# A change to a kernel

A Trainium2 kernel in Tile for eight cores. Each change is traced through the code before it is run; then its result is given, and at the end why.

## The inputs

From the reference program:

~~~python
D_MODEL = 1024
BATCH = 1
SEQ = 2048
DEPTH = 1
CTX_LEN = 256
GRID_W = 64
HG_HEADS = 8
HG_HEAD_DIM = 128
HG_WIDTH = HG_HEADS * HG_HEAD_DIM
CONV_GROUPS = 8
CONV_WIDTH = 1024
CONV_K = 3
MIX_WIDTH = HG_WIDTH + CONV_WIDTH
HG_COLS = 5 * HG_WIDTH
CONV_COLS = 4 * CONV_WIDTH
IN_COLS = HG_COLS + CONV_COLS
CHUNK = 64
EPS = 1e-6
kernel_name = 'hymba_hgrn2_shortconv_prefix_dit'
_drawn_inputs = setup_float32
def setup_float32(seed: int = 0) -> dict:
    key = jax.random.key(0)
    ks = jax.random.split(key, 13)
    f32 = jnp.float32
    x = jax.random.normal(ks[0], (BATCH, SEQ, D_MODEL), f32)
    c = jax.random.normal(ks[1], (BATCH, D_MODEL), f32)
    ctx = jax.random.normal(ks[2], (BATCH, CTX_LEN, D_MODEL), f32)
    c_ctx = jax.random.normal(ks[3], (D_MODEL,), f32)
    norm_w = 1.0 + 0.02 * jax.random.normal(ks[4], (DEPTH, D_MODEL), f32)
    w_ada = 0.5 * D_MODEL ** -0.5 * jax.random.normal(ks[5], (DEPTH, D_MODEL, 3 * D_MODEL), f32)
    b_ada = 0.02 * jax.random.normal(ks[6], (DEPTH, 3 * D_MODEL), f32)
    w_in = D_MODEL ** -0.5 * jax.random.normal(ks[7], (DEPTH, D_MODEL, IN_COLS), f32)
    hg_lb_logits = 0.1 * jax.random.normal(ks[8], (2, DEPTH + 1, HG_WIDTH), f32)
    hg_onorm_w = 1.0 + 0.02 * jax.random.normal(ks[9], (DEPTH, HG_HEAD_DIM), f32)
    conv_w = CONV_K ** -0.5 * jax.random.normal(ks[10], (DEPTH, CONV_K, CONV_WIDTH), f32)
    w_out = MIX_WIDTH ** -0.5 * jax.random.normal(ks[11], (DEPTH, MIX_WIDTH, D_MODEL), f32)
    final_norm_w = 1.0 + 0.02 * jax.random.normal(ks[12], (D_MODEL,), f32)
    return {'x': x, 'c': c, 'ctx': ctx, 'c_ctx': c_ctx, 'norm_w': norm_w, 'w_ada': w_ada,
            'b_ada': b_ada, 'w_in': w_in, 'hg_lb_logits': hg_lb_logits, 'hg_onorm_w': hg_onorm_w,
            'conv_w': conv_w, 'w_out': w_out, 'final_norm_w': final_norm_w}
def setup_float32(seed=0):
    import zlib
    import numpy as np
    out = dict(_drawn_inputs(seed))
    spreads = {}
    factors = {'ctx': 64.0,
     'c_ctx': 64.0,
     'norm_w': 6.53,
     'b_ada': 2.905,
     'hg_lb_logits': 33.684,
     'hg_onorm_w': 64.0,
     'final_norm_w': 8.357}
    for name, (base, spread) in spreads.items():
        noise = np.random.default_rng([zlib.crc32(name.encode()), seed]).standard_normal(out[name].shape)
        drawn = base * np.exp(spread * noise) if base else spread * noise
        out[name] = __import__('jax').numpy.asarray(drawn.astype(out[name].dtype))
    for name, factor in factors.items():
        out[name] = (out[name] * factor).astype(out[name].dtype)
    return out
def setup_inputs():
    return {k: jnp.asarray(v).astype(jnp.bfloat16) for k, v in setup_float32(0).items()}
~~~

## The kernel

This version passes the check below. Lines that stand in the diff are not repeated here, as marked.

~~~python
from concourse import mybir
import concourse.bass as bass
from concourse.masks import make_identity
from concourse.libnrt import (
    PhysicalAddress,
    get_dma_mask_from_physical,
    logical_to_physical_core_id,
)
BF = mybir.dt.bfloat16
F32 = mybir.dt.float32
I32 = mybir.dt.int32
U16 = mybir.dt.uint16
A = mybir.AluOpType
AF = mybir.ActivationFunctionType
EPS = 1e-6
MESH = ("core_a", "core_b", "hbm")
GROUPS = [list(range(8))]
def input_shard_spec():
    return {
        "w_ada": (None, None, MESH),
        "b_ada": (None, MESH),
        "hg_lb_logits": (None, None, MESH),
        "conv_w": (None, None, MESH),
    }
def kernel(tc, ins, outs):
    nc = tc.nc
    out = outs[0]
    V, G, S, PE, SY = nc.vector, nc.gpsimd, nc.scalar, nc.tensor, nc.sync
    pid = SY.partition_id()
# ... lines 30 to 67 stand in the diff
        identf = cst.tile([128, 128], F32, name="identf")
        V.tensor_copy(out=identf[:], in_=ident[:])
        ones = cst.tile([128, 128], BF, name="ones")
        V.memset(ones[:], 1.0)
        onesf = cst.tile([128, 128], F32, name="onesf")
        V.memset(onesf[:], 1.0)
        epst = cst.tile([128, 1], F32, name="epst")
        V.memset(epst[:], EPS)
        mhalf = cst.tile([128, 4], F32, name="mhalf")
        V.memset(mhalf[:], -0.5)
        ip = cst.tile([128, 32], I32, name="ip")
        it = cst.tile([128, 32], I32, name="it")
        G.iota(ip[:], pattern=[[0, 32]], base=0, channel_multiplier=1)
        G.iota(it[:], pattern=[[1, 32]], base=0, channel_multiplier=0)
        V.tensor_scalar(out=ip[:], in0=ip[:], scalar1=31, scalar2=None, op0=A.bitwise_and)
        V.tensor_tensor(out=ip[:], in0=ip[:], in1=it[:], op=A.bitwise_xor)
# ... lines 84 to 96 stand in the diff
                          rhs=sc[:, :, k], start=(k == 0), stop=(k == 7))
        ada1 = cst.tile([128, 3, 2], F32, name="ada1")
# ... lines 99 to 109 stand in the diff
        for v in range(2):
            V.scalar_tensor_tensor(out=gs[:, v, :], in0=adav[:, v, 8:16], scalar=1.0,
                                   in1=cols[:, 16:24], op0=A.add, op1=A.mult)
            V.tensor_copy(out=sh[:, v, :], in_=adav[:, v, 0:8])
        fa = cst.tile([128, 2], F32, name="fa")
        fb = cst.tile([128, 2], F32, name="fb")
        nfb = cst.tile([128, 2], F32, name="nfb")
        dl = cst.tile([128, 2], F32, name="dl")
        lg = cols[:, 24:28].rearrange("p (a b) -> p a b", b=2)
        V.tensor_tensor(out=dl[:], in0=lg[:, :, 0], in1=lg[:, :, 1], op=A.subtract)
        S.activation(out=dl[:], in_=dl[:], func=AF.Tanh, scale=0.5)
# ... lines 121 to 158 stand in the diff
        for h in range(3):
            n = NCH[h]
            T.append([cst.tile([128, 2, 128 >> l, n], F32, name=f"T{h}{l}", tag=f"T{n}_{l}", bufs=2 if l == 7 else 1) for l in range(8)])
            th.append([T[h][0][:, d] for d in range(2)])
            T16.append([cst.tile([128, 2, 128 >> l, n], BF, name=f"Tb{h}{l}", tag=f"Tb{n}_{l}") for l in range(7)])
            K.append(cst.tile([128, 2, 128, n], BF, name=f"K{h}"))
            VT.append(cst.tile([128, n, 128], BF, name=f"VT{h}"))
# ... lines 166 to 187 stand in the diff
            for d in range(2):
                V.tensor_scalar(out=T16[h][0][:, d], in0=th[h][d], scalar1=fb[:, d:d + 1],
                                scalar2=fa[:, d:d + 1], op0=A.mult, op1=A.add)
                V.tensor_scalar(out=K[h][:, d], in0=th[h][d], scalar1=nfb[:, d:d + 1],
                                scalar2=fb[:, d:d + 1], op0=A.mult, op1=A.add)
                G.tensor_scalar(out=th[h][d], in0=th[h][d], scalar1=fb[:, d:d + 1],
                                scalar2=fa[:, d:d + 1], op0=A.mult, op1=A.add)
            for l in range(7):
                src = T[h][l][:].rearrange("p d (b e) c -> p (d b) e c", e=2)
                G.tensor_tensor(out=T[h][l + 1][:].rearrange("p d b c -> p (d b) c"),
                                in0=src[:, :, 0, :], in1=src[:, :, 1, :], op=A.mult)
                if l < 6:
                    G.tensor_copy(out=T16[h][l + 1][:], in_=T[h][l + 1][:])
        def scale_blocks(h, l, arr, d, e):
            n, c = NCH[h], 1 << l
            x = arr[:, :, :, :].rearrange("p m (b e i) c -> p m b e i c", e=2, i=c)
            t = T16[h][l][:].rearrange("p d (b e) c -> p d b e c", e=2)
            dT, dA = d
            nb = 64 >> l
            a = x[:, dA, :, e]
            V.tensor_tensor(out=a, in0=a,
                            in1=t[:, dT, :, 1 - e, :].unsqueeze(2).broadcast_to([128, nb, c, n]), op=A.mult)
        def update(h, l):
            scale_blocks(h, l, K[h], (0, 0), 0)
            scale_blocks(h, l, K[h], (1, 1), 1)
            if h < 2:
                scale_blocks(h, l, Q[h], (0, 1), 1)
                scale_blocks(h, l, Q[h], (1, 0), 0)
        def interleaved(arr, l, j, ch):
            c = 1 << l
            full = arr[:]
            pstride = full.ap[0][0]
            off = full.offset + (32 * j) * 8 + ch
            return bass.AP(full.tensor, off, [[pstride, 128], [2 * c * 8, 16 // c], [128 * 8 + c * 8, 2], [8, c]])
# ... lines 222 to 228 stand in the diff
                            [[full.ap[0][0], 128], [2 * c * 8, 64 // c], [128 * 8 + c * 8, 2], [1, 8 * c]]))
            return x
        At = []
        def intra(h):
# ... lines 233 to 241 stand in the diff
                    PE.matmul(ps[b, 32 * ch:32 * ch + 32], lhsT=kd[:, b, ch], rhs=q[h][:, b, ch],
                              start=True, stop=True, tile_position=(0, 32 * j))
            S.activation(out=D[:].rearrange("p c t -> p (c t)"), in_=ps[:, 0:256], func=AF.Copy)
# ... lines 245 to 251 stand in the diff
                        PE.matmul(ps[32 * j:32 * j + 32, 32 * ch:32 * ch + 32], lhsT=x[:, 32 * j:32 * j + 32, ch],
                                  rhs=interleaved(Q[h], l, j, ch), start=True, stop=True, tile_position=(0, 32 * j))
                V.copy_predicated(out=D[:], mask=masks[:, l, :].unsqueeze(1).broadcast_to([128, 8, 32]),
                                  data=ps[:, 0:256].rearrange("p (c t) -> p c t", t=32))
                update(h, l)
# ... lines 257 to 263 stand in the diff
                    o = slice(32 * (j ^ 1), 32 * (j ^ 1) + 32)
                    PE.matmul(ps[b, 32 * ch:32 * ch + 32], lhsT=K[h][:, j & 1, b, ch], rhs=Q[h][:, (j & 1) ^ 1, o, ch],
                              start=True, stop=True, tile_position=(0, 32 * j))
            for j in range(4):
                b = slice(32 * j, 32 * j + 32)
# ... lines 269 to 275 stand in the diff
                    e = j // 2
                    o = slice(64 * (1 - e), 64 * (1 - e) + 64)
                    PE.matmul(ps[b, 64 * ch:64 * ch + 64], lhsT=K[h][:, e, b, ch], rhs=Q[h][:, 1 - e, o, ch],
                              start=True, stop=True, tile_position=(0, 32 * j))
            for e in range(2):
                b = slice(64 * e, 64 * e + 64)
                o = slice(64 * (1 - e), 64 * (1 - e) + 64)
                S.activation(out=at[b, :, o], in_=ps[b, :].rearrange("p (c t) -> p c t", t=64), func=AF.Copy)
            update(h, 6)
        KT = [cst.tile([128, 2, n, 128], BF, name=f"KT{h}", tag=f"KT{n}", bufs=1 if n == 2 else 2) for h, n in enumerate(NCH)]
# ... lines 286 to 350 stand in the diff
            a = [wk.tile([128, 8, 64], BF, name=f"cva{t}", tag=f"cva{t}", bufs=1) for t in range(3)]
            for t in range(3):
# ... lines 353 to 463 stand in the diff
~~~

## The check

Each version is built for the chip and then run in the instruction-level simulator with its race detector on. The run must end, and the outputs must be finite and agree with the reference within bounds. A version can fail by a data race, a semaphore race, a deadlock, NaN or inf, wrong values, a read of memory that it has not written, or a refusal by the build. The simulator fills memory that was never written with NaN and refuses most reads of bytes that still belong to an earlier tile. Tile gives a tile its slot at its first write; tiles of one tag take their slots in the order in which the code first writes them, while other ready work may be reordered; a deadlock over slots is found when the kernel is built. The race detector takes semaphore waits and drains, with what follows from them, as order. Queue order serves between TensorE's matmuls and transposes, except in the row-tile case below; on another engine it does not order a compute instruction's write after an earlier compute instruction's read, whatever the distance. It also counts as data races, when nothing orders them, two engines on one PSUM bank and 32-partition quadrant, reads included; two matmuls from different row tiles of one tiling mode into one bank and quadrant; and two Pool instructions in which different Q7 cores both read or both write the same 16 partitions, the cores being counted from each operand's start partition. A wait on an engine's compute instruction covers its earlier compute instructions. Most reads of SBUF or PSUM bytes last written under another tensor's name are refused, padding included.

## Change 1, to the kernel above

~~~diff
--- before.py
+++ after.py
@@ -30,38 +30,35 @@
     with (
         tc.sbuf_pool(name="cst", bufs=1) as cst,
         tc.sbuf_pool(name="wk", bufs=1) as wk,
-        tc.psum_pool(name="psum", bufs=8) as pp,
+        tc.psum_pool(name="psum", bufs=2) as pp,
     ):
-        def bank(dt=F32, n=512):
-            return pp.tile([128, n], dt, name="ps", tag="ps")
+        def bank(tag, name, dt=F32, n=512):
+            return pp.tile([128, n], dt, name=name, tag=tag)
         rows = cst.tile([35, 128], BF, name="rows")
-        def rowload(lo, n, src):
-            SY.dma_start(out=rows[lo:lo + n, :], in_=src)
-        rowload(0, 8, ins["c"][0].rearrange("(k p) -> k p", p=128))
-        rowload(8, 8, ins["c_ctx"][:].rearrange("(k p) -> k p", p=128))
-        rowload(32, 3, ins["b_ada"][0].rearrange("(k p) -> k p", p=128))
-        rowload(16, 8, ins["norm_w"][0].rearrange("(k p) -> k p", p=128))
-        rowload(24, 4, ins["hg_lb_logits"][:, :, :].rearrange("a b p -> (a b) p"))
-        rowload(28, 3, ins["conv_w"][0])
-        rowload(31, 1, ins["hg_onorm_w"][:, :])
-        wada = cst.tile([128, 8, 384], BF, name="wada", tag="ycv")
+        S.dma_start(out=rows[0:8, :], in_=ins["c"][0].rearrange("(k p) -> k p", p=128))
+        SY.dma_start(out=rows[8:16, :], in_=ins["c_ctx"][:].rearrange("(k p) -> k p", p=128))
+        wada = cst.tile([128, 8, 384], BF, name="wada", tag="ycv0")
         S.dma_start(out=wada[:], in_=ins["w_ada"][0].rearrange("(k p) c -> p k c", p=128))
-        xg = [cst.tile([128, 4, 1024], BF, name=f"xg{g}", tag="xg", bufs=4) for g in range(5)]
+        SY.dma_start(out=rows[32:35, :], in_=ins["b_ada"][0].rearrange("(k p) -> k p", p=128))
+        G.dma_start(out=rows[16:24, :], in_=ins["norm_w"][0].rearrange("(k p) -> k p", p=128))
+        G.dma_start(out=rows[24:28, :], in_=ins["hg_lb_logits"][:, :, :].rearrange("a b p -> (a b) p"))
+        G.dma_start(out=rows[28:31, :], in_=ins["conv_w"][0])
+        G.dma_start(out=rows[31:32, :], in_=ins["hg_onorm_w"][:, :])
+        xo = [cst.tile([128, 1024], BF, name=f"xo{h}") for h in range(2)]
+        xc = cst.tile([32, 1024], BF, name="xc", tag="xc")
+        for h in range(2):
+            for gg in range(2):
+                SY.dma_start(out=xo[h][64 * gg:64 * gg + 64, :],
+                             in_=ins["x"][0, bass.ds(pid * 64 + 512 * (2 * h + gg), 64), :])
+        SY.dma_start(out=xc[:], in_=ins["ctx"][0, bass.ds(pid * 32, 32), :])
         W = [cst.tile([128, 8, 128], BF, name=f"W{j}", tag=f"W{j}") for j in range(9)]
         wv = ins["w_in"][0].rearrange("(k p) (j c) -> p j k c", p=128, j=9)
-        def load_x(g):
-            for i in range(4 * g, min(4 * g + 4, 18)):
-                src = ins["x"][0, i * 128:(i + 1) * 128, :] if i < 16 else \
-                    ins["ctx"][0, (i - 16) * 128:(i - 15) * 128, :]
-                SY.dma_start(out=xg[g][:, i % 4, :], in_=src)
-        def load_w(j):
+        wo = [None] + [cst.tile([128, 4, 1024], BF, name=f"wo{q_}") for q_ in range(1, 4)]
+        def load_w(j, after=None):
+            if after is not None:
+                V.tensor_copy(out=W[j][0:1, 0, 0:1], in_=after)
             SY.dma_start(out=W[j][:], in_=wv[:, j, :, bass.ds(pid * 128, 128)])
-        load_x(0)
-        for j in (2, 3, 0, 1):
-            load_w(j)
-        for g in range(1, 5):
-            load_x(g)
-        for j in (6, 5, 7, 8, 4):
+        for j in (2, 3):
             load_w(j)
         ident = cst.tile([128, 128], BF, name="ident")
         make_identity(nc, ident[:])
@@ -84,13 +81,13 @@
         masks = cst.tile([128, 5, 32], U16, name="masks")
         for l in range(5):
             V.tensor_scalar(out=masks[:, l, :], in0=ip[:], scalar1=float(1 << l), scalar2=None, op0=A.is_ge)
-        pcol = bank(BF, 1024)
+        pcol = bank("tp", "pcol", BF, 1024)
         PE.transpose(pcol[:, 0:35], rows[:, :], ident[0:35, 0:35])
         cols = cst.tile([128, 35], F32, name="cols")
         V.tensor_copy(out=cols[:], in_=pcol[:, 0:35])
         sc = cst.tile([128, 2, 8], BF, name="sc")
         S.activation(out=sc[:].rearrange("p a k -> p (a k)"), in_=pcol[:, 0:16], func=AF.Silu)
-        pada = bank()
+        pada = bank("tp", "pada")
         for b in range(3):
             for k in range(8):
                 PE.matmul(pada[:, 2 * b:2 * b + 2], lhsT=wada[:, k, b * 128:(b + 1) * 128],
@@ -99,11 +96,12 @@
         ada = cst.tile([128, 8, 6], F32, name="ada")
         V.tensor_tensor(out=ada1[:], in0=pada[:, 0:6].rearrange("p (b v) -> p b v", b=3),
                         in1=cols[:, 32:35].unsqueeze(2).broadcast_to([128, 3, 2]), op=A.add)
-        with tc.collective(replica_groups=GROUPS, shared_outs=[ada[:]], sems=1) as cc:
-            (rs,) = cc.sems
-            inc = cc.remote_dma_broadcast_einops(
-                ada[:], ada1[:].rearrange("p b v -> p (b v)"), remote_sem=rs, repeat="R p f -> S p R f")
-            cc.wait_inc(rs, inc, acquire=[ada[:]])
+        hT = [cst.tile([128, 8, 512 if g < 4 else 256], BF, name=f"hT{g}", tag=f"hT{g}") for g in range(5)]
+        acc = tc.collective(replica_groups=GROUPS, shared_outs=[ada[:]] + [t[:] for t in hT], sems=6)
+        cc = acc.__enter__()
+        inc = cc.remote_dma_broadcast_einops(
+            ada[:], ada1[:].rearrange("p b v -> p (b v)"), remote_sem=cc.sems[5], repeat="R p f -> S p R f")
+        cc.wait_inc(cc.sems[5], inc, acquire=[ada[:]])
         adav = ada[:].rearrange("p r (b v) -> p v (r b)", v=2)
         gs = cst.tile([128, 2, 8], F32, name="gs")
         sh = cst.tile([128, 2, 8], F32, name="sh")
@@ -121,38 +119,51 @@
         V.tensor_scalar(out=fb[:], in0=dl[:], scalar1=-0.25, scalar2=0.25, op0=A.mult, op1=A.add)
         V.tensor_scalar(out=nfb[:], in0=dl[:], scalar1=0.25, scalar2=-0.25, op0=A.mult, op1=A.add)
         V.tensor_scalar(out=fa[:], in0=dl[:], scalar1=0.25, scalar2=0.75, op0=A.mult, op1=A.add)
-        hT = cst.tile([128, 8, 2304], BF, name="hT", tag="hT")
-        ssq = cst.tile([128, 20], F32, name="ssq")
-        rr = cst.tile([128, 20], F32, name="rr")
+        ssq = cst.tile([128, 3], F32, name="ssq")
+        rr = cst.tile([128, 3], F32, name="rr")
         junk = cst.tile([128, 1024], BF, name="junk")
-        def prep(g):
-            n = 4 if g < 4 else 2
-            v = 0 if g < 4 else 1
-            for i in range(4 * g, 4 * g + n):
-                S.activation(out=junk[:], in_=xg[g][:, i % 4, :], func=AF.Square, accum_out=ssq[:, i:i + 1])
-            sl = slice(4 * g, 4 * g + n)
-            G.tensor_scalar(out=rr[:, sl], in0=ssq[:, sl], scalar1=1.0 / 1024, scalar2=EPS, op0=A.mult, op1=A.add)
-            G.tensor_tensor(out=rr[:, sl], in0=rr[:, sl], in1=mhalf[:, 0:n], op=A.pow)
-            dg = wk.tile([128, 4, 128], BF, name="dg", tag="dg", bufs=2)
-            for i in range(n):
-                V.tensor_scalar(out=dg[:, i, :], in0=ident[:], scalar1=rr[:, 4 * g + i:4 * g + i + 1],
-                                scalar2=None, op0=A.mult)
+        hs = [cst.tile([128, 2, 8, 64], BF, name=f"hs{h}", tag=f"hs{h}") for h in range(2)] + [cst.tile([128, 8, 32], BF, name="hs2")]
+        def stats(h):
+            n = 128 if h < 2 else 32
+            x = (xo + [xc])[h]
+            S.activation(out=junk[0:n, :], in_=x[:], func=AF.Square, accum_out=ssq[0:n, h:h + 1])
+            sl = slice(h, h + 1)
+            G.tensor_scalar(out=rr[0:n, sl], in0=ssq[0:n, sl], scalar1=1.0 / 1024, scalar2=EPS, op0=A.mult, op1=A.add)
+            G.tensor_tensor(out=rr[0:n, sl], in0=rr[0:n, sl], in1=mhalf[0:n, 0:1], op=A.pow)
+            dg = wk.tile([128, 128], BF, name="dg", tag="dg", bufs=2)
+            V.tensor_scalar(out=dg[0:n, 0:n], in0=ident[0:n, 0:n], scalar1=rr[0:n, sl], scalar2=None, op0=A.mult)
+            pts = []
+            for b in range(2):
+                pt = bank("pj" if h == 0 else "cj" if h == 1 else "tp", f"pt{h}b{b}")
+                for k in range(4):
+                    PE.matmul(pt[:, k * n:(k + 1) * n], lhsT=x[:, (4 * b + k) * 128:(4 * b + k + 1) * 128],
+                              rhs=dg[0:n, 0:n], start=True, stop=True)
+                pts.append(pt)
+            return pts
+        def evac(h, pts):
+            n, v = (128, 0) if h < 2 else (32, 1)
             for k in range(8):
-                pt = bank()
-                for i in range(n):
-                    PE.matmul(pt[:, i * 128:(i + 1) * 128], lhsT=xg[g][:, i, k * 128:(k + 1) * 128],
-                              rhs=dg[:, i, :], start=True, stop=True)
-                o = hT[:, k, 512 * g:512 * g + 128 * n]
+                i = pts[k // 4][:, (k % 4) * n:(k % 4 + 1) * n]
+                if h < 2:
+                    i = i.rearrange("p (g t) -> p g t", g=2)
+                    o = hs[h][:, :, k, :]
+                else:
+                    o = hs[h][:, k, :]
                 if k % 2 == 0:
-                    V.tensor_scalar(out=o, in0=pt[:, 0:128 * n], scalar1=gs[:, v, k:k + 1],
+                    V.tensor_scalar(out=o, in0=i, scalar1=gs[:, v, k:k + 1],
                                     scalar2=sh[:, v, k:k + 1], op0=A.mult, op1=A.add)
                 else:
-                    S.activation(out=o, in_=pt[:, 0:128 * n], func=AF.Identity,
-                                 scale=gs[:, v, k:k + 1], bias=sh[:, v, k:k + 1])
-        def proj(j, t0, n):
-            ps = bank()
+                    S.activation(out=o, in_=i, func=AF.Identity, scale=gs[:, v, k:k + 1], bias=sh[:, v, k:k + 1])
+        def share(g):
+            src = hs[g // 2][:, g % 2] if g < 4 else hs[2][:]
+            return cc.remote_dma_broadcast_einops(hT[g][:], src, remote_sem=cc.sems[g], repeat="R p k t -> S p k (R t)")
+        def arrive(g, inc):
+            cc.wait_inc(cc.sems[g], inc, acquire=[hT[g][:]])
+        def proj(j, g, tag):
+            n = 512 if g < 4 else 256
+            ps = bank(tag, f"pj{j}g{g}")
             for k in range(8):
-                PE.matmul(ps[:, 0:n], lhsT=W[j][:, k, :], rhs=hT[:, k, t0:t0 + n], start=(k == 0), stop=(k == 7))
+                PE.matmul(ps[:, 0:n], lhsT=W[j][:, k, :], rhs=hT[g][:, k, :], start=(k == 0), stop=(k == 7))
             return ps
         NCH = (8, 8, 2)
         th, T, T16, K, Q, q, VT = [], [], [], [], [], [], []
@@ -166,22 +177,25 @@
             if h < 2:
                 Q.append(cst.tile([128, 2, 128, n], BF, name=f"Q{h}"))
                 q.append(cst.tile([128, 128, n], BF, name=f"q{h}", tag="q", bufs=2))
-        def hproj(g):
-            h, c0 = (g // 2, 4 * (g % 2)) if g < 4 else (2, 0)
-            n = 4 if g < 4 else 2
-            t0 = 512 * g
+        def place(g):
+            return (g // 2, 4 * (g % 2), 4) if g < 4 else (2, 0, 2)
+        def zproj(g):
+            h, c0, n = place(g)
             for d in range(2):
-                ps = proj(2 + d, t0, 128 * n)
+                ps = proj(2 + d, g, "pj")
                 S.activation(out=th[h][d][:, :, c0:c0 + n].rearrange("p t c -> p c t"),
                              in_=ps[:, 0:128 * n].rearrange("p (c t) -> p c t", t=128), func=AF.Tanh, scale=0.5)
-            if g < 4:
-                ps = proj(0, t0, 512)
-                S.activation(out=q[h][:, :, c0:c0 + n].rearrange("p t c -> p c t"),
-                             in_=ps[:].rearrange("p (c t) -> p c t", t=128), func=AF.Copy)
-            ps = bank()
+        def qproj(g):
+            h, c0, n = place(g)
+            ps = proj(0, g, "pj")
+            S.activation(out=q[h][:, :, c0:c0 + n].rearrange("p t c -> p c t"),
+                         in_=ps[:].rearrange("p (c t) -> p c t", t=128), func=AF.Copy)
+        def vproj(g):
+            h, c0, n = place(g)
+            ps = bank("pj", f"pj1g{g}")
             for i in range(n):
                 for k in range(8):
-                    PE.matmul(ps[:, i * 128:(i + 1) * 128], lhsT=hT[:, k, t0 + 128 * i:t0 + 128 * i + 128],
+                    PE.matmul(ps[:, i * 128:(i + 1) * 128], lhsT=hT[g][:, k, 128 * i:128 * i + 128],
                               rhs=W[1][:, k, :], start=(k == 0), stop=(k == 7))
             S.activation(out=VT[h][:, c0:c0 + n, :].rearrange("p c v -> p (c v)"), in_=ps[:, 0:128 * n], func=AF.Copy)
         def fprep(h):
@@ -222,7 +236,7 @@
         def merged(arr, l):
             c = 1 << l
             full = arr[:]
-            x = wk.tile([128, 128, 8], BF, name="X", tag="X", bufs=1)
+            x = cst.tile([128, 128, 8], BF, name="X", tag="hs0")
             V.tensor_copy(
                 out=x[:].rearrange("p (b e i) c -> p b e (i c)", e=2, i=c),
                 in_=bass.AP(full.tensor, full.offset,
@@ -233,9 +247,9 @@
             At.append(cst.tile([128, 8, 128], BF, name=f"At{h}"))
             at = At[h]
             D = wk.tile([128, 8, 32], BF, name="D", tag="D", bufs=2)
-            kd = wk.tile([128, 128, 8], BF, name="kd", tag="kd", bufs=1)
+            kd = cst.tile([128, 128, 8], BF, name="kd", tag="xc")
             V.tensor_tensor(out=kd[:], in0=K[h][:, 0], in1=K[h][:, 1], op=A.add)
-            ps = bank()
+            ps = bank("lv", f"lvd{h}")
             for ch in range(8):
                 for j in range(4):
                     b = slice(32 * j, 32 * j + 32)
@@ -245,7 +259,7 @@
             V.tensor_tensor(out=Q[h][:, 1], in0=q[h][:], in1=T16[h][0][:, 0], op=A.mult)
             V.tensor_tensor(out=Q[h][:, 0], in0=q[h][:], in1=T16[h][0][:, 1], op=A.mult)
             for l in range(5):
-                ps = bank()
+                ps = bank("lv", f"lv{l}h{h}")
                 x = merged(K[h], l)
                 for ch in range(8):
                     for j in range(4):
@@ -257,7 +271,7 @@
             for j in range(4):
                 b = slice(32 * j, 32 * j + 32)
                 V.tensor_copy(out=at[b, :, b], in_=D[b, :, :])
-            ps = bank()
+            ps = bank("lv", f"lv5h{h}")
             for ch in range(8):
                 for j in range(4):
                     b = slice(32 * j, 32 * j + 32)
@@ -269,7 +283,7 @@
                 o = slice(32 * (j ^ 1), 32 * (j ^ 1) + 32)
                 S.activation(out=at[b, :, o], in_=ps[b, 0:256].rearrange("p (c t) -> p c t", t=32), func=AF.Copy)
             update(h, 5)
-            ps = bank()
+            ps = bank("lv", f"lv6h{h}")
             for ch in range(8):
                 for j in range(4):
                     b = slice(32 * j, 32 * j + 32)
@@ -286,65 +300,75 @@
         def ktrans(h):
             n = NCH[h]
             for d in range(2):
-                ps = bank(BF, 1024)
+                ps = bank("tp", f"kt{h}{d}", BF, 1024)
                 for ch in range(n):
                     PE.transpose(ps[:, ch * 128:(ch + 1) * 128], K[h][:, d, :, ch], ident[:])
                 S.activation(out=KT[h][:, d].rearrange("p c k -> p (c k)"), in_=ps[:, 0:128 * n], func=AF.Copy)
-        St = [cst.tile([128, 16, 128], BF, name=f"St{d}") for d in range(2)]
+        St = [[cst.tile([128, 8, 128], BF, name=f"St{d}{h}") for h in range(2)] for d in range(2)]
         sctx = cst.tile([128, 2, 128], BF, name="sctx")
-        def umm(d, cidx):
-            h, ch = (2, cidx - 16) if cidx >= 16 else (cidx // 8, cidx % 8)
-            ps = bank()
-            PE.matmul(ps[:, 0:128], lhsT=KT[h][:, d, ch, :], rhs=VT[h][:, ch, :], start=True, stop=True)
-            return ps, T[h][7][:, d, 0, ch:ch + 1]
-        def states():
+        def state(d, c):
+            return St[d][c // 8][:, c % 8, :]
+        def ubank(d, chunks):
+            ps = bank(("tp", "pj")[d], f"u{d}c{chunks[0]}")
+            for i, c in enumerate(chunks):
+                h, ch = (2, c - 16) if c >= 16 else (c // 8, c % 8)
+                PE.matmul(ps[:, 128 * i:128 * i + 128], lhsT=KT[h][:, d, ch, :], rhs=VT[h][:, ch, :], start=True, stop=True)
+            return ps
+        def decay(d, c):
+            h, ch = (2, c - 16) if c >= 16 else (c // 8, c % 8)
+            return T[h][7][:, d, 0, ch:ch + 1]
+        def ctx_states():
             for d in range(2):
-                first, second = ((16, 17), (17, 16))[d]
-                ps, _ = umm(d, first)
+                order = ((16, 17), (17, 16))[d]
+                ps = ubank(d, order)
                 V.tensor_copy(out=sctx[:, d, :], in_=ps[:, 0:128])
-                ps, t = umm(d, second)
-                V.scalar_tensor_tensor(out=St[d][:, 0 if d == 0 else 15, :], in0=sctx[:, d, :], scalar=t,
-                                       in1=ps[:, 0:128], op0=A.mult, op1=A.add)
-            for s in range(15):
-                for d in range(2):
-                    c = s if d == 0 else 15 - s
+                V.scalar_tensor_tensor(out=state(d, 0 if d == 0 else 15), in0=sctx[:, d, :], scalar=decay(d, order[1]),
+                                       in1=ps[:, 128:256], op0=A.mult, op1=A.add)
+        def chain(plan):
+            banks = [ubank(d, ch) for d, ch in plan]
+            for i in range(4):
+                for (d, ch), ps in zip(plan, banks):
+                    c = ch[i]
                     nx = c + 1 if d == 0 else c - 1
-                    ps, t = umm(d, c)
-                    V.scalar_tensor_tensor(out=St[d][:, nx, :], in0=St[d][:, c, :], scalar=t,
-                                           in1=ps[:, 0:128], op0=A.mult, op1=A.add)
-        yhg = cst.tile([128, 2048], BF, name="yhg")
-        ycv = cst.tile([128, 2048], BF, name="ycv", tag="ycv")
-        sg = [cst.tile([128, 1024], BF, name=f"sg{h}", tag="q", bufs=2) for h in range(2)]
+                    if 0 <= nx <= 15:
+                        V.scalar_tensor_tensor(out=state(d, nx), in0=state(d, c), scalar=decay(d, c),
+                                               in1=ps[:, 128 * i:128 * i + 128], op0=A.mult, op1=A.add)
+        yhg = [cst.tile([128, 8, 128], BF, name=f"yhg{h}") for h in range(2)]
+        ycv = [cst.tile([128, 8, 128], BF, name=f"ycv{h}", tag=f"ycv{h}") for h in range(2)]
+        sg = [cst.tile([128, 512], BF, name=f"sg{g}", tag=f"sg{g}") for g in range(4)]
+        def slot(y, g):
+            return y[g // 2][:, :, 64 * (g % 2):64 * (g % 2) + 64]
+        def byrank(a):
+            return a.rearrange("p (r i) -> p r i", i=64)
         def outputs(g):
             h, c0 = g // 2, 4 * (g % 2)
-            po = bank()
+            po = bank("lv", f"po{g}")
             for i in range(4):
                 ch, c = c0 + i, 4 * g + i
                 o = po[:, i * 128:(i + 1) * 128]
                 PE.matmul(o, lhsT=VT[h][:, ch, :], rhs=At[h][:, ch, :], start=True, stop=False)
-                PE.matmul(o, lhsT=St[0][:, c, :], rhs=Q[h][:, 1, :, ch], start=False, stop=False)
-                PE.matmul(o, lhsT=St[1][:, c, :], rhs=Q[h][:, 0, :, ch], start=False, stop=True)
+                PE.matmul(o, lhsT=state(0, c), rhs=Q[h][:, 1, :, ch], start=False, stop=False)
+                PE.matmul(o, lhsT=state(1, c), rhs=Q[h][:, 0, :, ch], start=False, stop=True)
             sq = wk.tile([128, 512], BF, name="sq", tag="sq", bufs=1)
             S.activation(out=sq[:], in_=po[:], func=AF.Square)
-            p2 = bank()
+            p2 = bank("lv", f"pss{g}")
             PE.matmul(p2[:], lhsT=ones[:], rhs=sq[:], start=True, stop=True)
-            ln = wk.tile([128, 512], F32, name="ln", tag="ln", bufs=1)
+            ln = cst.tile([128, 512], F32, name="ln", tag="xc")
             S.activation(out=ln[:], in_=p2[:], func=AF.Ln, scale=1.0 / 128, bias=epst[:, 0:1])
             rs_ = wk.tile([128, 512], BF, name="rs_", tag="rs_", bufs=1)
             S.activation(out=rs_[:], in_=ln[:], func=AF.Exp, scale=-0.5)
             y1 = wk.tile([128, 512], BF, name="y1", tag="y1", bufs=1)
             V.scalar_tensor_tensor(out=y1[:], in0=po[:], scalar=cols[:, 31:32], in1=rs_[:], op0=A.mult, op1=A.mult)
-            V.tensor_tensor(out=yhg[:, 512 * g:512 * g + 512], in0=y1[:], in1=sg[g // 2][:, 512 * (g % 2):512 * (g % 2) + 512], op=A.mult)
+            V.tensor_tensor(out=slot(yhg, g), in0=byrank(y1[:]), in1=byrank(sg[g][:]), op=A.mult)
         up = [cst.tile([128, 8, 66], BF, name=f"up{i}") for i in range(2)]
         for u in up:
             V.memset(u[:, :, 0:1], 0.0)
             V.memset(u[:, :, 65:66], 0.0)
         def conv(g):
-            t0 = 512 * g
-            ps = proj(7, t0, 512)
+            ps = proj(7, g, "cj")
             cg = wk.tile([128, 512], BF, name="cg", tag="cg", bufs=2)
             S.activation(out=cg[:], in_=ps[:], func=AF.Copy)
-            ps = proj(5, t0, 512)
+            ps = proj(5, g, "cj")
             u = up[g % 2]
             V.tensor_tensor(out=u[:, :, 1:65], in0=ps[:].rearrange("p (r w) -> p r w", w=64),
                             in1=cg[:].rearrange("p (r w) -> p r w", w=64), op=A.mult)
@@ -353,111 +377,130 @@
                 G.tensor_scalar(out=a[t][:], in0=u[:, :, t:t + 64], scalar1=cols[:, 28 + t:29 + t], scalar2=None, op0=A.mult)
             G.tensor_tensor(out=a[0][:], in0=a[0][:], in1=a[1][:], op=A.add)
             G.tensor_tensor(out=a[0][:], in0=a[0][:], in1=a[2][:], op=A.add)
-            ps = proj(8, t0, 512)
+            ps = proj(8, g, "cj")
             sl = wk.tile([128, 512], BF, name="sl", tag="sl", bufs=2)
             S.activation(out=sl[:], in_=ps[:], func=AF.Silu)
-            ps = proj(6, t0, 512)
+            ps = proj(6, g, "cj")
             bv = wk.tile([128, 512], BF, name="bv", tag="bv", bufs=2)
             V.tensor_tensor(out=bv[:], in0=ps[:], in1=a[0][:].rearrange("p r w -> p (r w)"), op=A.mult)
-            V.tensor_tensor(out=ycv[:, t0:t0 + 512], in0=bv[:], in1=sl[:], op=A.mult)
+            V.tensor_tensor(out=slot(ycv, g), in0=byrank(bv[:]), in1=byrank(sl[:]), op=A.mult)
         def gate(g):
-            ps = proj(4, 512 * g, 512)
-            S.activation(out=sg[g // 2][:, 512 * (g % 2):512 * (g % 2) + 512], in_=ps[:], func=AF.Silu)
+            ps = proj(4, g, "cj")
+            return S.activation(out=sg[g][:], in_=ps[:], func=AF.Silu)
         yar = [[cst.tile([128, 8, 128], BF, name=f"yar{b}{h}", tag=f"W{2 * b + h}") for h in range(2)] for b in range(2)]
         def a2a(b, h):
-            src = (yhg, ycv)[b]
+            src = (yhg, ycv)[b][h]
             dst = yar[b][h]
             with tc.collective(replica_groups=GROUPS, shared_outs=[dst[:]], sems=1) as cc:
                 (r_,) = cc.sems
-                inc_ = cc.remote_dma_broadcast_einops(
-                    dst[:], src[:, 1024 * h:1024 * h + 1024].rearrange("p (s f) -> p s f", s=8),
-                    remote_sem=r_, rearrange="R p S f -> S p R f")
+                inc_ = cc.remote_dma_broadcast_einops(dst[:], src[:], remote_sem=r_, rearrange="R p S f -> S p R f")
                 cc.wait_inc(r_, inc_, acquire=[dst[:]])
-        prep(0)
-        prep(1)
-        hproj(0)
-        prep(2)
-        hproj(1)
-        prep(3)
-        fprep(0)
-        hproj(2)
-        prep(4)
-        intra(0)
-        hproj(3)
-        hproj(4)
-        fprep(2)
-        fprep(1)
-        for l in range(7):
-            update(2, l)
-        ktrans(2)
-        ktrans(0)
-        intra(1)
-        ktrans(1)
-        states()
-        wo = [cst.tile([128, 4, 1024], BF, name=f"wo{q_}", tag="xg", bufs=4) for q_ in range(4)]
-        xo = cst.tile([128, 2, 1024], BF, name="xo", tag="Tb8_0")
-        for q_ in (2, 3, 0, 1):
+        p0 = stats(0)
+        evac(0, p0)
+        i0, i1 = share(0), share(1)
+        load_w(0, hs[0][0:1, 0, 7, 0:1])
+        load_w(1, hs[0][0:1, 0, 7, 0:1])
+        p1 = stats(1)
+        evac(1, p1)
+        p2 = stats(2)
+        evac(2, p2)
+        i2, i3, i4 = share(2), share(3), share(4)
+        for j in (7, 5, 8, 6, 4):
+            load_w(j, hs[2][0:1, 7, 0:1])
+        for q_ in (2, 3, 1):
             SY.dma_start(out=wo[q_][:], in_=ins["w_out"][0, 512 * q_:512 * q_ + 512].rearrange("(k p) c -> p k c", p=128))
-        for h in range(2):
-            SY.dma_start(out=xo[:, h, :], in_=ins["x"][0, bass.ds(pid * 128 + h * 1024, 128), :])
-        for g in range(4):
-            conv(g)
-            if g % 2:
-                a2a(1, g // 2)
-        for g in range(4):
-            gate(g)
-        fg = cst.tile([128, 2, 1024], BF, name="fg", tag="KT8", bufs=2)
-        gbc, fnw = fg[:, 0, :], fg[:, 1, :]
-        SY.dma_start(out=fnw, in_=ins["final_norm_w"][:].unsqueeze(0).broadcast_to([128, 1024]))
+        for g, i in enumerate((i0, i1, i2, i3, i4)):
+            arrive(g, i)
+        acc.__exit__(None, None, None)
+        gbc = cst.tile([128, 1024], BF, name="gbc")
+        fnw = cst.tile([128, 1024], BF, name="fnw")
+        SY.dma_start(out=fnw[:], in_=ins["final_norm_w"][:].unsqueeze(0).broadcast_to([128, 1024]))
         for hh in range(2):
-            pg = bank()
+            pg = bank("tp", f"pg{hh}")
             for i in range(4):
                 dgf = wk.tile([128, 128], F32, name="dgf", tag="dgf", bufs=2)
                 V.tensor_scalar(out=dgf[:], in0=identf[:], scalar1=adav[:, 0, 16 + 4 * hh + i:17 + 4 * hh + i],
                                 scalar2=None, op0=A.mult)
                 PE.matmul(pg[:, i * 128:(i + 1) * 128], lhsT=onesf[:], rhs=dgf[:], start=True, stop=True)
             S.activation(out=gbc[:, 512 * hh:512 * hh + 512], in_=pg[:], func=AF.Copy)
-        for g in range(4):
+        for h in range(2):
+            for p in (zproj, qproj, vproj):
+                p(2 * h)
+                p(2 * h + 1)
+            fprep(h)
+            intra(h)
+            if h == 0:
+                zproj(4)
+                vproj(4)
+                fprep(2)
+                for l in range(7):
+                    update(2, l)
+                ktrans(2)
+                ctx_states()
+                ktrans(0)
+                chain([(0, (0, 1, 2, 3))])
+                chain([(0, (4, 5, 6, 7))])
+        ktrans(1)
+        chain([(1, (15, 14, 13, 12)), (0, (8, 9, 10, 11))])
+        chain([(1, (11, 10, 9, 8)), (0, (12, 13, 14, 15))])
+        for g in (2, 3):
             outputs(g)
+        a2a(0, 1)
+        chain([(1, (7, 6, 5, 4))])
+        chain([(1, (3, 2, 1, 0))])
+        for g in (1, 0):
+            outputs(g)
+        a2a(0, 0)
+        for g in (2, 3, 0, 1):
+            last = gate(g)
+        with tc.issue_after(last.ins):
+            S.preload_act_table_set("natural_log_exp_and_others")
+        wo[0] = cst.tile([128, 4, 1024], BF, name="wo0", tag="T8_0")
+        SY.dma_start(out=wo[0][:], in_=ins["w_out"][0, 0:512].rearrange("(k p) c -> p k c", p=128))
+        for q_ in (2, 3, 1, 0):
+            for k in range(4):
+                V.tensor_tensor(out=wo[q_][:, k, :], in0=wo[q_][:, k, :], in1=gbc[:], op=A.mult)
+        for g in (2, 3, 0, 1):
+            conv(g)
             if g % 2:
-                a2a(0, g // 2)
-        fint = cst.tile([128, 2, 8, 1024], BF, name="fint", tag="hT")
-        fot = cst.tile([128, 2, 1024], BF, name="fot", tag="KT8", bufs=2)
-        x1t = cst.tile([128, 2, 1024], F32, name="x1t", tag="T8_0")
-        fin = [fint[:, h] for h in range(2)]
-        fo = [fot[:, h] for h in range(2)]
-        with tc.collective(replica_groups=GROUPS, shared_outs=[fint[:]], sems=2) as fcc:
-            for h in range(2):
-                x1 = x1t[:, h]
-                pc = [bank(), bank()]
+                a2a(1, g // 2)
+        fin = [[cst.tile([128, 8, 512], BF, name=f"fin{h}{c}", tag=f"hT{2 * h + c}") for c in range(2)] for h in range(2)]
+        with tc.collective(replica_groups=GROUPS, shared_outs=[fin[h][c][:] for h in range(2) for c in range(2)], sems=4) as fcc:
+            for h in (1, 0):
+                pc = [bank("pj" if h else "tp", f"pc{h}{c}") for c in range(2)]
+                s2 = wk.tile([128, 4], F32, name="s2", tag="s2", bufs=2)
                 for b in (1, 0):
-                    for r in range(8):
-                        for c in range(2):
-                            PE.matmul(pc[c][:], lhsT=yar[b][h][:, r, :], rhs=wo[2 * b + r // 4][:, r % 4, 512 * c:512 * c + 512],
-                                      start=(b == 1 and r == 0), stop=(b == 0 and r == 7))
+                    for c in range(2):
+                        cs = slice(512 * c, 512 * c + 512)
+                        if b:
+                            PE.matmul(pc[c][:], lhsT=ident[:], rhs=xo[h][:, cs], start=True, stop=False)
+                        for r in range(8):
+                            PE.matmul(pc[c][:], lhsT=yar[b][h][:, r, :], rhs=wo[2 * b + r // 4][:, r % 4, cs],
+                                      start=False, stop=(b == 0 and r == 7))
+                for c in range(2):
+                    S.activation(out=junk[:, 512 * c:512 * c + 512], in_=pc[c][:], func=AF.Square, accum_out=s2[:, c:c + 1])
+                    if c == 0:
+                        V.tensor_scalar(out=s2[:, 2:3], in0=s2[:, 0:1], scalar1=1.0 / 1024, scalar2=EPS, op0=A.mult, op1=A.add)
+                S.activation(out=s2[:, 3:4], in_=s2[:, 1:2], func=AF.Ln, scale=1.0 / 1024, bias=s2[:, 2:3])
+                S.activation(out=s2[:, 3:4], in_=s2[:, 3:4], func=AF.Exp, scale=-0.5)
                 for c in range(2):
                     cs = slice(512 * c, 512 * c + 512)
-                    V.tensor_tensor(out=x1[:, cs], in0=pc[c][:], in1=gbc[:, cs], op=A.mult)
-                V.tensor_tensor(out=x1, in0=x1, in1=xo[:, h, :], op=A.add)
-                s2 = wk.tile([128, 2], F32, name="s2", tag="s2", bufs=2)
-                S.activation(out=junk[:], in_=x1, func=AF.Square, accum_out=s2[:, 0:1])
-                S.activation(out=s2[:, 1:2], in_=s2[:, 0:1], func=AF.Ln, scale=1.0 / 1024, bias=epst[:, 0:1])
-                S.activation(out=s2[:, 1:2], in_=s2[:, 1:2], func=AF.Exp, scale=-0.5)
-                V.scalar_tensor_tensor(out=fo[h], in0=x1, scalar=s2[:, 1:2], in1=fnw, op0=A.mult, op1=A.mult)
-                if True:
-                    r_ = fcc.sems[h]
+                    fo = cst.tile([128, 512], BF, name=f"fo{h}{c}", tag=f"sg{2 * h + c}")
+                    V.scalar_tensor_tensor(out=fo[:], in0=pc[c][:], scalar=s2[:, 3:4], in1=fnw[:, cs], op0=A.mult, op1=A.mult)
+                    r_ = fcc.sems[2 * h + c]
                     for arm in tc.SwitchCoreId([mybir.EngineType.Pool], n=128):
                         r = arm.logical % 8
                         base = arm.logical - r
                         t = logical_to_physical_core_id(base)
                         pa = PhysicalAddress.from_phys(t)
                         m = get_dma_mask_from_physical(int(arm) % 128, t)
-                        fcc.remote_dma(fin[h][:, r, :], fo[h], remote_sem=r_, pid=pa.pnc, routing_id=pa.rid,
+                        fcc.remote_dma(fin[h][c][:, r, :], fo[:], remote_sem=r_, pid=pa.pnc, routing_id=pa.rid,
                                       dma_engine_mask=m)
                         if r == 0:
                             tot = sum(bin(get_dma_mask_from_physical(logical_to_physical_core_id(base + s), t)).count("1")
                                       for s in range(8))
-                            fcc.wait_inc(r_, tot, acquire=[fin[h]])
-                with tc.If(pid == 0):
-                    for r in range(8):
-                        SY.dma_start(out=out[0, h * 1024 + r * 128:h * 1024 + (r + 1) * 128, :], in_=fin[h][:, r, :])
+                            fcc.wait_inc(r_, tot, acquire=[fin[h][c][:]])
+                    with tc.If(pid == 0):
+                        for gg in range(2):
+                            SY.dma_start(out=out[0, 512 * (2 * h + gg):512 * (2 * h + gg) + 512, cs].rearrange("(r i) c -> i r c", i=64),
+                                         in_=fin[h][c][64 * gg:64 * gg + 64, :, :])
~~~

### Trace

1. Hunks in order.
 - Pools and loads: one PSUM tag of 8 becomes `bank(tag, name)` with `bufs=2`. `xg` goes; each core loads `xo[0..1]` (64 rows of each 512) and `xc` (32 rows). `wo[1..3]` gets its own space, `wada` goes to tag `ycv0`, and `load_w` gains a one-element V write.
 - Setup: `pcol`, `pada` in tag `tp`.
 - Collective: `acc` stays open, shares `ada` and five `hT[g]`, 6 semaphores.
 - `prep` becomes `stats`/`evac`/`share`/`arrive`; `proj` takes `g`.
 - `hproj` splits into `zproj`, `qproj`, `vproj`.
 - `X` moves to tag `hs0`, `kd` to `xc`; the level banks to `lv`.
 - States become `ubank`, `ctx_states`, `chain`; `St` splits by half.
 - `yhg`, `ycv` and `sg` split; `sg[g]` has tag `sg{g}`; `ln` goes to `xc`.
 - Main sequence is reordered; gate folded into `wo`, residual folded into PSUM; `fin` in tags `hT0..3`, `fo` in `sg0..3`.

2. PSUM. The tags printed are `tp`, `pj`, `cj`, `lv`, two banks each: 8 banks of 2 KiB, which is the eight the Trainium skill gives per partition. `ubank` holds 4 x 128 fp32 = one bank. Within a `chain` of two entries, d=0 uses `tp` and d=1 uses `pj`, one bank each. No tag needs a third live bank there.

3. Space, in bytes per partition.
 - Inputs and weights: `rows` 256, `xo` 4096, `xc` 2048, `ycv0` 6144, `ycv1` 2048, `W` 18432, `wo[1..3]` 24576: 57600.
 - `T8` 16384, `T2` 4128, `Tb8` 8128, `Tb2` 2048, `K` 9216, `VT` 4608, `Q` 8192, `q` 4096: 114400.
 - Small constants, padded to 32: 2912, giving 117312.
 - `hT` 36864, `hs` 4608, `junk` 2048, `At` 4096, `KT` 9216, `St` 8192, `sctx` 512: 182848.
 - `yhg` 4096, `sg` 4096, `up` 2112, `gbc` and `fnw` 4096: 197248.
 - `wk`: 14912. Total 212160.
 224 KiB less the 16 KiB descriptor scratch is about 208 KiB, in bytes about 212,800, so about 650 bytes remain. This closes on the printed tiles, narrowly.

4. Token order. `xo[h][64*gg + i]` holds token `512*(2h+gg) + 64*pid + i`. `evac` views 128 columns as `(g t)` and writes `hs[h][:, :, k, :]`. `share(g)` sends `hs[g // 2][:, g % 2]`, shape [128, 8, 64], into `(R t)` = 8 x 64 = 512 columns. Column 64R+t of `hT[g]` is therefore token 512g+64R+t. For the context, 8 x 32 = 256. The final store `(r i) c -> i r c` inverts the map. Correct.

5. `stats(2)`: `lhsT=x[:, ...]` has 32 partitions and 128 columns, `rhs=dg[0:32, 0:32]`; the output is 128 x 32. `ssq`, `rr` and `junk` are accessed on 0:32 after being written there. `evac` lets V and S read one bank alternately; the accesses are in one PSUM tile, whose same-bank pairs Tile serialises.

6. `load_w(0, hs[0][0:1, 0, 7, 0:1])`: S writes that element at k=7, V copies it to `W[0]`, then the DMA overwrites it. Source and target are both [1, 1] and bf16. For `hs[2][0:1, 7, 0:1]` the same holds.

7. Tag order. `hs0`: `hs[0]`, then five `X` for h=0 and five for h=1. `xc`: `xc`, `kd`, `kd`, then `ln` four times. `T8_0`: `T[0][0]` (zproj(0)), `T[1][0]` (zproj(2), after `fprep(0)`), `wo[0]`. Each holder's last printed use precedes the next first write. Sizes match: 2048, 2048 and 8192 bytes. Does the outgoing DMA from `hs[0]` finish before `X` is written? It is an access by a Tile instruction, so the release depends on it; how the collective reports local completion is not printed.

8. Semaphores: `sems[0..4]` serve one share each, `sems[5]` serves `ada`, and each is waited on once. All five shares precede all five `arrive` calls in the code. No wait is printed ahead of the increment it needs.

9. States. `ctx_states` seeds state(0,0) and state(1,15). `chain([(0,(0,1,2,3))])` writes 1..4, the next 5..8, then 9..12, then 13..15 (nx=16 is skipped). Direction 1: 15..12 writes 14..11; 11..8 writes 10..7. So before `outputs(2)` and `outputs(3)`, c = 8..15 exists in both directions. The remaining chains give 6..0 before `outputs(1)` and `outputs(0)`. States are complete.

10. Operands of `outputs(2)`, the first call. `VT[1]`, `At[1]` and `Q[1]` are written by `vproj(2/3)`, `intra(1)` and `update`. `po`, `sq`, `ln`, `rs_`, `y1` are written inside. The last line is `V.tensor_tensor(out=slot(yhg, g), in0=byrank(y1[:]), in1=byrank(sg[g][:]), op=A.mult)`. Who has written `sg[2]`? The tile is declared by `sg = [cst.tile([128, 512], BF, name=f"sg{g}", tag=f"sg{g}") ...]`, which writes nothing. The only printed writer is `return S.activation(out=sg[g][:], in_=ps[:], func=AF.Silu)` in `gate(g)`.

11. Where is `gate` called? In the main sequence: `for g in (2, 3): outputs(g)`, `a2a(0, 1)`, two chains, `for g in (1, 0): outputs(g)`, `a2a(0, 0)`, and only then `for g in (2, 3, 0, 1): last = gate(g)`. No earlier call stands in `chain`, `intra`, `conv` or the h loop. The old sequence ran all four `gate(g)` before any `outputs(g)`.

12. Can the scheduler repair this? Dependencies follow the traced order: the read of `sg[2]` comes before its first write, so at most a write-after-read edge results, which puts `gate(2)` after the read. The tile also has no slot until that later write. `sg2` has no earlier tile under its tag, and `fo` (tag `sg{2h+c}`) is written later still. So the operand holds nothing that any instruction has written. The same happens for g = 3, 1 and 0.

13. What follows if execution proceeds: the simulator fills unwritten memory with NaN, and the product would enter `yhg[1]`, travel by `a2a(0, 1)` and reach the output. The NaN is a consequence; the read of unwritten memory comes first, and Tile may notice it already when the slot is missing.

14. The remaining tail. `wo` is scaled by `gbc`, written by S earlier. `PE.matmul(pc[c][:], lhsT=ident[:], rhs=xo[h][:, cs], start=True, stop=False)` opens the group; 8 + 8 matmuls follow and the last has `stop`. `s2[:, 2:3]` is the first half's sum/1024 + EPS and serves as the bias of `Ln` on the second half: mean square plus EPS. `fin` takes the `hT0..3` slots after the conv projections. No further fault is seen.

15. Forecast. Space is tight but closes on what is printed, and token order, chains and semaphores close. The certain fault on every schedule is the read of `sg[g]` in `outputs(g)` ahead of `gate(g)`, first at g = 2: memory never written, read before its tile has a slot. A report as a build refusal or as NaN is the lesser possibility.

Verdict before the run: it reads memory that it has not written, or goes out of bounds (chance of passing: 3 in 100).

### Result

The version read memory that it had not written, or went out of bounds.

~~~text
concourse.bass_interp.WorkerFailure: Worker process crashed during simulation: 1 (exit code 1), 2 (exit code 1), 3 (exit code 1), 4 (exit code 1), 5 (exit code 1), 6 (exit code 1), 7 (exit code 1), 8 (exit code 1)
Worker 1 raised RuntimeError: Attempt to read data for sbuf tensor sg2_298 (id: 122) accessed memory that's uninitialized
(The other workers' errors are in this exception's `raised`, and on stderr.)
~~~

## Trying a fix

Steps 10 to 12 found this fault: worker 1's `sg2_298` (id 122) is `sg[2]`, read by `outputs(2)` before `gate(2)`. All four gates must precede the first `outputs`. Moving their loop with its preload mends every `sg[g]` and keeps the order of `outputs`.

~~~diff
--- before.py
+++ after.py
@@ -444,4 +444,8 @@
         chain([(1, (15, 14, 13, 12)), (0, (8, 9, 10, 11))])
         chain([(1, (11, 10, 9, 8)), (0, (12, 13, 14, 15))])
+        for g in (2, 3, 0, 1):
+            last = gate(g)
+        with tc.issue_after(last.ins):
+            S.preload_act_table_set("natural_log_exp_and_others")
         for g in (2, 3):
             outputs(g)
@@ -452,8 +456,4 @@
             outputs(g)
         a2a(0, 0)
-        for g in (2, 3, 0, 1):
-            last = gate(g)
-        with tc.issue_after(last.ins):
-            S.preload_act_table_set("natural_log_exp_and_others")
         wo[0] = cst.tile([128, 4, 1024], BF, name="wo0", tag="T8_0")
         SY.dma_start(out=wo[0][:], in_=ins["w_out"][0, 0:512].rearrange("(k p) c -> p k c", p=128))
~~~

Each `sg[g]` is now written before its reader is traced, so every product waits for its gate. `W[4]` and all `hT[g]` are ready by then, the `cj` banks have been evacuated, and no tile or byte is added. The `fo` tiles still follow the last reads of `sg`. The remaining risk is a second fault in the reordered tail, in slot release or in the collectives, which the early crash hid. Chance of passing: 82 in 100.

The patched version passed the check.

The run confirms that writing all four gates first removes the fault; the patched version was not run on a chip. It cures the fault and gives up only the place of the gates and of the table preload behind `a2a(0, 0)`. "All four gates must precede the first `outputs`" is too strong: each `outputs(g)` reads only `sg[g]`, so `gate(g)` could stand directly before it. No run tested the preload's move alone.

## Why change 1 failed

The rule is the check's: most operands, those of a `V.tensor_tensor` multiply among them, must have been written before they are read. Dependencies follow traced order, so a producer traced later cannot supply it. Before the change, all four gates ran before any `outputs`.

A chip would be harmed too (not run there): the multiply would take whatever bytes lay in SBUF instead of the Silu gate, and `a2a(0, 1)` would send wrong `yhg` data on.

The trace in hindsight. The forecast was right, and by the real cause. Steps 10 and 11 decided it, and both hold.

The space sum of step 3 recounts to 212160 bytes, about 650 below the roughly 212,800 that a kernel can use, and the repair adds no tile. The chain ranges of step 9 recount too.

Steps 13 and 15 left a refusal by the build open, step 13 with "Tile may notice it already when the slot is missing"; the build went through and the simulator refused the read. That also settles the NaN of step 13: the run stopped at the read, not at a NaN. Step 7 left local completion of the sends from `hs[0]` open as not printed; the patched version keeps those lines and passed.

To carry over. When a change reorders calls of helper functions that share tiles, list for every tile a helper reads the call that writes it, and check that this call comes earlier in the main sequence; a `tile()` declaration writes nothing.
